# A change to a kernel

A Trainium2 kernel in Tile for eight cores. Each change is traced through the code before it is run; then its result is given, and at the end why.

## The reference

~~~python
import jax
import jax.numpy as jnp
from jax import lax
import numpy as np
D_MODEL = 1024
BATCH = 1
SEQ = 512
DEPTH = 2
CHUNK = 64
N_META = 16
N_HEADS_A = 8
HEAD_DIM = 64
D_A = N_HEADS_A * HEAD_DIM
N_IDX_HEADS = 8
IDX_DIM = HEAD_DIM
TOPK_MAX = 256
POOL_WINDOWS = (2, 4, 8, 16)
N_POOL_GROUPS = len(POOL_WINDOWS)
D_B = D_MODEL // 2
POOL_GROUP_DIM = D_B // N_POOL_GROUPS
Q_BLOCK = 128
ROPE_THETA = 10000.0
EPS = 1e-6
NEG_INF = -1e30
IN_WIDTHS = (D_A, HEAD_DIM, HEAD_DIM, D_A, D_B, D_B, N_IDX_HEADS * IDX_DIM, IDX_DIM, N_IDX_HEADS, 2 * D_MODEL)
D_IN = sum(IN_WIDTHS)
kernel_name = 'hybrid_dsa_pool_gated_block'
def rms_norm(x, g):
    xf = x.astype(jnp.float32)
    y = xf * lax.rsqrt(jnp.mean(xf * xf, axis=-1, keepdims=True) + EPS)
    return (y * g.astype(jnp.float32)).astype(x.dtype)
def rope_tables(length, dim):
    inv_freq = 1.0 / (ROPE_THETA ** (jnp.arange(0, dim, 2, dtype=jnp.float32) / dim))
    ang = jnp.arange(length, dtype=jnp.float32)[:, None] * inv_freq[None, :]
    ang = jnp.concatenate([ang, ang], axis=-1)
    return jnp.cos(ang), jnp.sin(ang)
def apply_rope(x, cos, sin):
    half = x.shape[-1] // 2
    xf = x.astype(jnp.float32)
    rot = jnp.concatenate([-xf[..., half:], xf[..., :half]], axis=-1)
    return (xf * cos + rot * sin).astype(x.dtype)
def chunk_id(pos):
    return jnp.where(pos < N_META, 0, 1 + (pos - N_META) // CHUNK)
def indexer_sparse_attention(q, k, v, q_idx, k_idx, w_idx, k_top):
    B, T = q.shape[0], q.shape[1]
    n_blk = -(-T // Q_BLOCK)
    t_pad = n_blk * Q_BLOCK
    def to_blocks(a):
        a = jnp.pad(a, [(0, 0), (0, t_pad - T)] + [(0, 0)] * (a.ndim - 2))
        return jnp.moveaxis(a.reshape((B, n_blk, Q_BLOCK) + a.shape[2:]), 1, 0)
    key_chunk = chunk_id(jnp.arange(T))
    query_chunk = chunk_id(jnp.arange(t_pad)).reshape(n_blk, Q_BLOCK)
    k_idx_f = k_idx.astype(jnp.float32)
    idx_scale = (N_IDX_HEADS ** -0.5) * (IDX_DIM ** -0.5)
    attn_scale = HEAD_DIM ** -0.5
    gather = jax.vmap(lambda table, ids: table[ids])
    def one_block(args):
        qb, qib, wib, qcb = args
        s = jnp.einsum('bqhd,bkd->bqhk', qib.astype(jnp.float32), k_idx_f)
        score = jnp.einsum('bqhk,bqh->bqk', jax.nn.relu(s), wib.astype(jnp.float32) * idx_scale)
        visible = key_chunk[None, :] <= qcb[:, None]
        score = jnp.where(visible[None], score, NEG_INF)
        _, sel = lax.top_k(score, k_top)
        valid = key_chunk[sel] <= qcb[None, :, None]
        kg = gather(k, sel)
        vg = gather(v, sel)
        logits = jnp.einsum('bqhd,bqkd->bqhk', qb, kg).astype(jnp.float32) * attn_scale
        logits = jnp.where(valid[:, :, None, :], logits, NEG_INF)
        p = jax.nn.softmax(logits, axis=-1).astype(vg.dtype)
        return jnp.einsum('bqhk,bqkd->bqhd', p, vg)
    out = lax.map(one_block, (to_blocks(q), to_blocks(q_idx), to_blocks(w_idx), query_chunk))
    return jnp.moveaxis(out, 0, 1).reshape(B, t_pad, N_HEADS_A, HEAD_DIM)[:, :T]
def multiscale_pool(u, pool_w, pool_b, pool_s):
    B, T, C = u.shape
    G = POOL_GROUP_DIM
    uf = u.astype(jnp.float32)
    cs = jnp.concatenate([jnp.zeros((B, 1, C), jnp.float32), jnp.cumsum(uf, axis=1)], axis=1)
    t1 = jnp.arange(1, T + 1, dtype=jnp.float32)
    means = []
    for g, w in enumerate(POOL_WINDOWS):
        csg = cs[..., g * G:(g + 1) * G]
        lag = jnp.concatenate([jnp.zeros((B, w, G), jnp.float32), csg[:, :T + 1 - w]], axis=1)
        cnt = jnp.minimum(t1, float(w))
        means.append((csg[:, 1:] - lag[:, 1:]) / cnt[None, :, None])
    pooled = (jnp.concatenate(means, axis=-1) - uf).astype(u.dtype).reshape(B, T, N_POOL_GROUPS, G)
    mixed = jnp.einsum('btgc,gcd->btgd', pooled, pool_w) + pool_b.reshape(N_POOL_GROUPS, G)
    return mixed.reshape(B, T, C) * pool_s
def hybrid_layer(x, norm_g, w_in, qn_g, kn_g, pool_w, pool_b, pool_s, w_a, w_b, w_out, cos, sin, k_top):
    B, T, _ = x.shape
    h = rms_norm(x, norm_g)
    proj = jnp.einsum('btd,de->bte', h, w_in)
    q, k, v, gate_a, u_b, gate_b, q_idx, k_idx, w_idx, merge = jnp.split(
        proj, np.cumsum(IN_WIDTHS)[:-1].tolist(), axis=-1)
    cos_h, sin_h = cos[:, None, :], sin[:, None, :]
    q = apply_rope(rms_norm(q.reshape(B, T, N_HEADS_A, HEAD_DIM), qn_g), cos_h, sin_h)
    k = apply_rope(rms_norm(k, kn_g), cos, sin)
    q_idx = apply_rope(q_idx.reshape(B, T, N_IDX_HEADS, IDX_DIM), cos_h, sin_h)
    k_idx = apply_rope(k_idx, cos, sin)
    attn = indexer_sparse_attention(q, k, v, q_idx, k_idx, w_idx, k_top).reshape(B, T, D_A)
    y_a = jnp.einsum('bte,ed->btd', attn * jax.nn.silu(gate_a), w_a)
    pooled = multiscale_pool(u_b, pool_w, pool_b, pool_s)
    y_b = jnp.einsum('bte,ed->btd', pooled * jax.nn.silu(gate_b), w_b)
    g_a, g_b = jnp.split(jax.nn.sigmoid(merge), 2, axis=-1)
    return x + jnp.einsum('btd,de->bte', g_a * y_a + g_b * y_b, w_out)
def setup_float32(seed: int = 0) -> dict:
    key = jax.random.key(0)
    ks = jax.random.split(key, 12)
    def nrm(k, shape, scale):
        return scale * jax.random.normal(k, shape, jnp.float32)
    return {
        'x': nrm(ks[0], (BATCH, SEQ, D_MODEL), 1.0),
        'meta_tokens': nrm(ks[1], (N_META, D_MODEL), 1.0),
        'norm_gain': 1.0 + nrm(ks[2], (DEPTH, D_MODEL), 0.05),
        'w_in': nrm(ks[3], (DEPTH, D_MODEL, D_IN), D_MODEL ** -0.5),
        'q_norm_gain': 1.0 + nrm(ks[4], (DEPTH, HEAD_DIM), 0.05),
        'k_norm_gain': 1.0 + nrm(ks[5], (DEPTH, HEAD_DIM), 0.05),
        'pool_w': nrm(ks[6], (DEPTH, N_POOL_GROUPS, POOL_GROUP_DIM, POOL_GROUP_DIM), POOL_GROUP_DIM ** -0.5),
        'pool_b': nrm(ks[7], (DEPTH, D_B), 0.02),
        'pool_scale': 1.0 + nrm(ks[8], (DEPTH, D_B), 0.1),
        'w_branch_a': nrm(ks[9], (DEPTH, D_A, D_MODEL), D_A ** -0.5),
        'w_branch_b': nrm(ks[10], (DEPTH, D_B, D_MODEL), D_B ** -0.5),
        'w_out': nrm(ks[11], (DEPTH, D_MODEL, D_MODEL), D_MODEL ** -0.5),
    }
def reference_float32(x, meta_tokens, norm_gain, w_in, q_norm_gain, k_norm_gain, pool_w, pool_b, pool_scale,
              w_branch_a, w_branch_b, w_out):
    B, S, _ = x.shape
    k_top = min(TOPK_MAX, S // 4)
    meta = jnp.broadcast_to(meta_tokens.astype(x.dtype)[None], (B, N_META, D_MODEL))
    h = jnp.concatenate([meta, x], axis=1)
    T = S + N_META
    cos, sin = rope_tables(T, HEAD_DIM)
    for l in range(DEPTH):
        h = hybrid_layer(h, norm_gain[l], w_in[l], q_norm_gain[l], k_norm_gain[l], pool_w[l], pool_b[l],
                         pool_scale[l], w_branch_a[l], w_branch_b[l], w_out[l], cos, sin, k_top)
    return h[:, N_META:]
_drawn_inputs = setup_float32
def setup_float32(seed=0):
    import zlib
    import numpy as np
    out = dict(_drawn_inputs(seed))
    spreads = {}
    factors = {'q_norm_gain': 8.0, 'k_norm_gain': 8.0, 'pool_b': 6.016}
    for name, (base, spread) in spreads.items():
        noise = np.random.default_rng([zlib.crc32(name.encode()), seed]).standard_normal(out[name].shape)
        drawn = base * np.exp(spread * noise) if base else spread * noise
        out[name] = jnp.asarray(drawn.astype(out[name].dtype))
    for name, factor in factors.items():
        out[name] = (out[name] * factor).astype(out[name].dtype)
    return out
def setup_inputs():
    return {k: jnp.asarray(v).astype(jnp.bfloat16) for k, v in setup_float32(0).items()}
def reference(**inputs):
    out = reference_float32(**{k: v.astype(jnp.float32) for k, v in inputs.items()})
    return jax.tree.map(lambda v: v.astype(jnp.bfloat16), out)
~~~

## The kernel

This version passes the check below. Parts that the changes do not touch are left out, as marked.

~~~python
import ml_dtypes
import numpy as np
from concourse import mybir
import concourse.bass as bass
from concourse.dve_ops import TENSOR_TENSOR_REDUCE_ADD_MIN
BF = mybir.dt.bfloat16
F16 = mybir.dt.float16
F32 = mybir.dt.float32
F32R = mybir.dt.float32r
A = mybir.AluOpType
AF = mybir.ActivationFunctionType
GROUPS = [list(range(8))]
NT = 80
EPS = 1e-6
NR = 11
def input_shard_spec():
# ... lines 17 to 23 stand in the diff
        cos, sin = np.cos(ang).astype(np.float32).T, np.sin(ang).astype(np.float32).T
        tab[c, :, 0:80] = np.concatenate([cos, cos, cos, cos], 0)
        tab[c, :, 80:160] = np.concatenate([sin, sin, sin, sin], 0)
        for half in range(2):
            own = (64 * np.arange(8)[:, None] + 32 * half + np.arange(32)[None, :]).reshape(-1)
# ... lines 29 to 36 stand in the diff
    pair = (q[:, None] == q[None, :]).astype(np.float32)
    rot = np.zeros((128, 128), np.float32)
    for b in (0, 64):
        for d in range(32):
            rot[b + d + 32, b + d] = -1.0
            rot[b + d, b + d + 32] = 1.0
    rotd = np.zeros((128, 128), np.float32)
    rotd[0:64, 0:64] = rotd[0:64, 64:128] = rot[0:64, 0:64]
    sel_a, sel_b = pair.copy(), pair.copy()
    sel_a[64:], sel_b[:64] = 0.0, 0.0
    swd = np.zeros((128, 128), np.float32)
    swd[0:64] = sel_a[0:64][np.arange(64) ^ 32]
    return np.concatenate([ident, sel_a, rot, rotd, swd, sel_b], 1).astype(ml_dtypes.bfloat16)
def _pool_table():
    inv = np.zeros((4, 16), np.float32)
    for g, w in enumerate((2, 4, 8, 16)):
        inv[g] = w / np.minimum(np.arange(1, 17), w)
    return np.broadcast_to(inv.reshape(1, 64), (128, 64)).astype(np.float32)
def kernel(tc, ins, outs):
# ... lines 56 to 60 left out
    pid_sp = nc.sync.partition_id()
    pid_g = nc.gpsimd.partition_id()
    with (
        tc.sbuf_pool(name="const", bufs=1) as cst,
# ... lines 65 to 68 left out
        tc.psum_pool(name="lg", bufs=2) as plg,
        tc.manual_schedule(),
    ):
        V, S, P, T = nc.vector, nc.scalar, nc.gpsimd, nc.tensor
        w_in = ins["w_in"]
        def pj(shape, dt=F32):
            return ppj.tile(shape, dt, name="pj", tag="pj")
        def lg(shape):
            return plg.tile(shape, F32, name="lg", tag="lg")
        xr = cst.tile([NT, 1024], BF, name="xr")
        nc.sync.dma_start(out=xr[0:64, :], in_=ins["x"][0])
        gb = cst.tile([128, 768], BF, name="gb")
        S.dma_start(out=gb[:], in_=gtab[:, :])
        nc.sync.dma_start(out=xr[64:80, :], in_=ins["meta_tokens"][:, :])
        sv0 = cst.tile([16, 128], BF, name="sv0")
        S.dma_start(out=sv0[:], in_=ins["norm_gain"].rearrange("l (k p) -> (l k) p", p=128))
        sg4 = cst.tile([4, 64], BF, name="sg4")
        def wsrc(l, a, b):
            return w_in[l].rearrange("(k p) n -> p k n", p=128)[:, :, a if b is None else slice(a, b)]
        W = [dict(), dict()]
        def load_w(l, key, gated=True):
            d = W[l]
            def dma(o, i):
                if gated:
                    P.memset(o[0:1, 0, 0:1], 0.0)
                nc.sync.dma_start(out=o, in_=i)
            if key == "I":
                t = wp.tile([128, 8, 584], BF, name="WI")
                dma(t[:, 0:4, :], wsrc(l, 2176, 2760)[:, 0:4, :])
                dma(t[:, 4:8, :], wsrc(l, 2176, 2760)[:, 4:8, :])
            elif key == "Q":
                t = wp.tile([128, 8, 640], BF, name="WQ")
                dma(t[:, :, 512:640], wsrc(l, 512, 640))
                dma(t[:, :, 0:512], wsrc(l, 0, 512))
            elif key == "U":
                t = wp.tile([128, 8, 512], BF, name="WU")
                dma(t[:], wsrc(l, 1152, 1664))
            elif key == "G":
                t = wp.tile([128, 8, 384], BF, name="WG")
                dma(t[:, :, 0:128], wsrc(l, bass.ds(pid_sp * 128 + (pid_sp >> 2) * 512 + 640, 128), None))
                dma(t[:, :, 128:384], wsrc(l, bass.ds(pid_sp * 256 + 2760, 256), None))
            elif key == "A":
                t = wp.tile([128, 4, 1024], BF, name="WA")
                dma(t[:], ins["w_branch_a"][l].rearrange("(k p) n -> p k n", p=128))
            elif key == "B":
                t = wp.tile([128, 4, 1024], BF, name="WB")
                dma(t[:], ins["w_branch_b"][l].rearrange("(k p) n -> p k n", p=128))
            elif key == "O":
                t = wp.tile([128, 8, 1024], BF, name="WO")
                for hf in range(2):
                    s = slice(512 * hf, 512 * hf + 512)
# ... lines 120 to 134 stand in the diff
        invt = cst.tile([128, 64], F32, name="invt")
        onesr = cst.tile([128, 128], F32R, name="onesr")
        V.memset(onesr[:].bitcast(F32), 1.0 / 1024.0)
        blkr = cst.tile([128, 128], F32R, name="blkr")
        V.memset(blkr[:].bitcast(F32), 0.0)
        V.memset(blkr[0:64, 0:64].bitcast(F32), 1.0 / 64.0)
        V.memset(blkr[64:128, 64:128].bitcast(F32), 1.0 / 64.0)
        ones1 = cst.tile([128, 1], F32, name="ones1")
        V.memset(ones1[:], 1.0)
        neg = cst.tile([128, 1], F32, name="neg")
        V.memset(neg[:], -1.0)
        mm = cst.tile([128, 16 * NR - 126], F32, name="mm")
        V.memset(mm[:], -1e29)
        epsc = cst.tile([128, 2], F32, name="epsc")
        V.memset(epsc[:, 0:1], EPS)
        V.memset(epsc[:, 1:2], float(np.log(0.125)))
        zer = cst.tile([128, 512], BF, name="zer")
        V.memset(zer[:], 0.0)
        def pe_busy(n):
            t = lg([128, 512])
# ... lines 155 to 161 left out
        QI = cst.tile([128, 4, 2, 64], F16, name="QI")
        U = cst.tile([128, 4, 112], F32, name="U")
        P.memset(U[:], 0.0)
        send = wk.tile([128, 128], F32, name="send")
        P.memset(send[64:128, 64:96], 0.0)
        idb, sel = gb[:, 0:128], (gb[:, 128:256], gb[:, 640:768])
        gf = cst.tile([128, 640], F32, name="gf")
# ... lines 169 to 171 left out
        cosT, sinT, vmask = ct[:, 0:80], ct[:, 80:160], ct[:, 160:424]
        id16 = cst.tile([128, 128], F16, name="id16")
        vec = cst.tile([128, 40], F32, name="vec")
        ps = pj([128, 16], BF)
# ... lines 176 to 178 left out
        for hf in range(2):
            ps = pj([128, 4, NT], BF)
# ... lines 181 to 185 left out
        g4 = cst.tile([64, 4], F32, name="g4")
        def small_vectors(step):
            if step == 1:
# ... lines 189 to 193 left out
            ps = pj([64, 4], BF)
            T.transpose(ps[:], sg4[:], idb[0:4, 0:4])
            V.tensor_copy(g4[:], ps[:])
        css = []
        def scaled_tables(l):
            cs = cst.tile([128, 4, NT], F32, name=f"cs{l}")
            for i in (1, 0):
                for j, tab in enumerate((cosT, sinT)):
                    col = 32 + 4 * i + 2 * j + l
                    P.tensor_scalar(out=cs[:, 2 * i + j, :], in0=tab, scalar1=vec[:, col : col + 1], scalar2=None, op0=A.mult)
            css.append(cs)
        def bc(ap, n):
# ... lines 206 to 219 stand in the diff
            s = halves[hf]
            S.activation(out=sq[:, s, :], in_=src, func=AF.Square)
            V.tensor_tensor(out=xg[:, s, :], in0=src, in1=vec[:, 8 * l + 4 * hf : 8 * l + 4 * hf + 4].unsqueeze(2).broadcast_to([128, 4, NT]), op=A.mult)
        def norm_tiles():
            sq = wk.tile([128, 8, NT], F32R, name="sq", tag="LS")
            xg = wk.tile([128, 8, NT], F32, name="xg", tag="t25b")
            return sq, xg
        sq, xg = norm_tiles()
        for hf in range(2):
            norm_half(hf, xp[hf][:], 0, sq, xg)
        for l in range(2):
            last = l == 1
            Wl = W[l]
            nt = 64 if last else NT
# ... lines 234 to 239 left out
            S.activation(out=rstd[:], in_=rstd[:], func=AF.Exp, scale=-0.5)
            if l == 0:
                V.tensor_copy(gf[:], gb[:, 0:640])
                V.tensor_copy(id16[:], idb)
                V.tensor_copy(ind[:], idb[0:4, 0:4].unsqueeze(2).broadcast_to([4, 4, NT]))
# ... lines 245 to 247 left out
            for s in halves:
                V.tensor_tensor(out=h32[:, s, :], in0=xg[:, s, :], in1=bc(rstd[:], 4), op=A.mult)
                S.copy(out=hi[:, s, :], in_=h32[:, s, :])
            for s in halves:
                V.tensor_tensor(out=lo[:, s, :], in0=h32[:, s, :], in1=hi[:, s, :], op=A.subtract)
            if l == 0:
                for hf in range(2):
                    S.copy(out=xT[:, halves[hf], :], in_=xp[hf][:])
            hio = wk.tile([128, 8, 64], F16, name="hio")
            P.tensor_copy(hio[:], hi[:, :, 0:64])
# ... lines 258 to 278 left out
            if last:
                ofull = wk.tile([128, 2, 8, 256], BF, name="ofull")
                shared += [ofull[:, 0, :, 0:128], ofull[:, 0, :, 128:256], ofull[:, 1]]
            with tc.collective(replica_groups=GROUPS, shared_outs=shared, sems=len(shared)) as cc:
# ... lines 283 to 285 left out
                S.copy(out=raw[:], in_=ps0[:])
# ... lines 287 to 292 left out
                V.tensor_tensor(out=kr[:, 0, :], in0=psk[:, 0, :], in1=cosT, op=A.mult)
                V.tensor_tensor(out=kr[:, 1, :], in0=psk[:, 1, :], in1=sinT, op=A.mult)
                ks = wk.tile([128, NT], F32, name="ks")
                V.tensor_tensor(out=ks[:], in0=kr[:, 0, :], in1=kr[:, 1, :], op=A.add)
                kir = wk.tile([128, 2, 64], F16, name="kir")
                P.tensor_copy(kir[:, 0, :], ks[:, 0:64])
                P.tensor_tensor(out=kir[:, 1, :], in0=ks[:, 0:64], in1=kir[:, 0, :], op=A.subtract)
                cc.remote_dma_broadcast_einops(KIr, kir[:].rearrange("p j f -> p (j f)"), remote_sem=cc.sems[0], repeat="R p f -> S p R f")
                cc.wait_inc(cc.sems[0], 16, acquire=[KIr])
                cc.remote_dma_broadcast_einops(hall[:].rearrange("p r k f -> p r (k f)"), hio[:].rearrange("p k f -> p (k f)"), remote_sem=cc.sems[1], repeat="R p f -> S p R f")
                cc.wait_inc(cc.sems[1], 16, acquire=[hall[:]])
                P.tensor_copy(KIm[:, 0, :], ks[:, 64:80])
                P.tensor_tensor(out=KIm[:, 1, :], in0=ks[:, 64:80], in1=KIm[:, 0, :], op=A.subtract)
# ... lines 306 to 317 stand in the diff
                        if i is None:
                            nc.sync.dma_start(out=pw[:], in_=ins["pool_w"].rearrange("l g c d -> c (l g) d"))
                        else:
                            nc.sync.dma_start(out=o, in_=i)
                else:
                    load_w(1, "U")
                    load_w(1, "G")
                WU, WG = Wl["U"], Wl["G"]
                qir = wk.tile([128, 4, 64], F32, name="qir")
                qt = wk.tile([128, 2, 4, 64], F32, name="qt")
                def q_half(g):
                    s = slice(2 * g, 2 * g + 2)
                    S.copy(out=qir[:, s, :], in_=psq[g][:, 0])
                    V.tensor_tensor(out=qt[:, 0, s, :], in0=qir[:, s, :], in1=bc(cosT[:, 0:64], 2), op=A.mult)
                def q_rot(g):
                    s = slice(2 * g, 2 * g + 2)
                    T.matmul(psq[g][:, 1].rearrange("p a b -> p (a b)"), lhsT=rot, rhs=qir[:, s, :].rearrange("p a b -> p (a b)"), start=True, stop=True, skip_group_check=True)
                    V.tensor_tensor(out=qt[:, 1, s, :], in0=psq[g][:, 1], in1=bc(sinT[:, 0:64], 2), op=A.mult)
                    V.tensor_tensor(out=qir[:, s, :], in0=qt[:, 0, s, :], in1=qt[:, 1, s, :], op=A.add)
                    S.copy(out=QI[:, s, 0, :], in_=qir[:, s, :])
                    S.copy(out=QI[0:64, s, 1, :], in_=QI[64:128, s, 0, :])
# ... lines 339 to 358 left out
                S.copy(out=wrow[:], in_=psw[:])
                if last:
# ... lines 361 to 370 left out
                S.copy(out=wcol[:], in_=psw[:])
                if last:
                    xrows(1)
                acc_s = {0: vmask}
                def score_mm(h):
                    sp = lg([128, 264]) if h % 3 < 2 else pj([128, 264])
# ... lines 377 to 386 left out
                    if c in acc_s:
                        V.scalar_tensor_tensor(out=Sc[:], in0=R[:], scalar=w, in1=acc_s[c], op0=A.mult, op1=A.add)
                    else:
                        V.tensor_scalar(out=Sc[:], in0=R[:], scalar1=w, scalar2=None, op0=A.mult)
# ... lines 391 to 394 left out
                for h in range(8):
                    score_mm(h)
                    if last and h in (1, 2):
                        S.copy(out=xs[hp[h - 1], :], in_=xrow[h - 1][:].rearrange("p a b -> p (a b)"))
# ... lines 399 to 405 left out
                    elif h == 6:
                        S.copy(out=rawk[:], in_=ps0[:])
                        psv = pj([64, NT])
                        proj(psv[:], cols(WQ, 576, 64), parts=rest)
                Sc = wk.tile([128, 264], F32, name="Sc")
                V.tensor_tensor(out=Sc[:], in0=acc_s[0], in1=acc_s[1], op=A.add)
# ... lines 412 to 416 left out
                S.copy(out=qraw[:], in_=psq2[:, :, 0:nt])
# ... lines 418 to 427 left out
                S.copy(out=send16[0:64, 128:192], in_=psv[:, 0:64])
                S.copy(out=vT[:], in_=psv[:, 64:80])
# ... lines 430 to 432 left out
                psb = pj([128, NT])
                T.matmul(psb[:], lhsT=blkr[:], rhs=ksq[:], start=True, stop=True)
                krs = wk.tile([128, NT], F32, name="krs")
                S.activation(out=krs[:], in_=psb[:], func=AF.Ln, bias=epsc[:, 0:1])
                S.activation(out=krs[:], in_=krs[:], func=AF.Exp, scale=-0.5)
                for p in range(2, 4):
                    proj(psu[:, p, :], cols(WU, 128 * p, 128), parts=rest)
                S.copy(out=send16[:, 192:256].rearrange("p (g t) -> p g t", g=4), in_=psu[:, :, 48:64])
                S.copy(out=RV16[:, 0, 192:256].rearrange("p (g t) -> p g t", g=4), in_=psu[:, :, 64:80])
                S.copy(out=U[:, :, 48:112], in_=psu[:, :, 0:64])
                S.copy(out=U[:, :, 16:32], in_=psu[:, :, 64:80])
                UW = wk.tile([128, 4, NT], F32, name="UW")
                for g in range(4):
                    S.activation(out=UW[:, g, :], in_=psu[:, g, :], func=AF.Copy, scale=float(2 << g))
# ... lines 447 to 449 left out
                def gate_tile(t):
                    ps = pj([128, 512])
                    gate_mm(ps, t, 0)
                    gate_mm(ps, t, 1)
                    return ps
                def sigmoid_steps(out, src, tmp):
                    return (
                        lambda: S.activation(out=tmp, in_=src, func=AF.Exp, scale=-1.0),
                        lambda: S.activation(out=tmp, in_=tmp, func=AF.Ln, bias=1.0),
                        lambda: S.activation(out=out, in_=tmp, func=AF.Exp, scale=-1.0),
                    )
                def sigmoid(out, src, tmp):
                    S.activation(out=tmp, in_=src, func=AF.Exp, scale=-1.0)
                    S.activation(out=tmp, in_=tmp, func=AF.Ln, bias=1.0)
                    S.activation(out=out, in_=tmp, func=AF.Exp, scale=-1.0)
                psx = pj([128, 512])
                psn, gmm = psx[:, 0 : 4 * nt].rearrange("p (a b) -> p a b", a=4), psx[:, 320:368].rearrange("p (a b) -> p a b", a=3)
                T.matmul(psn, lhsT=blkr[:], rhs=qsq[:], start=True, stop=True, skip_group_check=True)
                if not last:
                    for t in range(3):
                        for k in range(8):
                            T.matmul(gmm[:, t, :], lhsT=WG[:, k, 128 * t : 128 * t + 128], rhs=hi[:, k, 64:80], start=k == 0, stop=k == 7, skip_group_check=True)
                rq = wk.tile([128, 4, nt], F32, name="rq")
# ... lines 473 to 482 stand in the diff
                    1: lambda: V.tensor_tensor(out=q1[:, 0], in0=qraw[:], in1=bc(cs[:, 0, 0:nt], 4), op=A.mult),
                    2: lambda: V.tensor_tensor(out=k2[:, 0:2, :], in0=psk[:], in1=cs[:, 2:4, :], op=A.mult),
                    3: lambda: V.tensor_tensor(out=q1[:, 1], in0=psr[:], in1=bc(cs[:, 1, 0:nt], 4), op=A.mult),
                }
                LN = 8 * NR
                LO = 128 - LN
                sw = wk.tile([128, 264], F32, name="sw")
                m8 = wk.tile([128, LN], F32, name="m8")
# ... lines 491 to 499 left out
                P.tensor_tensor(out=k2[:, 2, :], in0=k2[:, 0, :], in1=k2[:, 1, :], op=A.add)
                P.tensor_tensor(out=k2[:, 3, :], in0=k2[:, 2, :], in1=krs[:], op=A.mult)
                P.tensor_copy(send16[:, 0:64], k2[:, 3, 0:64])
                P.tensor_tensor(out=send16[:, 64:128], in0=k2[:, 3, 0:64], in1=send16[:, 0:64], op=A.subtract)
                cc.remote_dma_broadcast_einops(RV[:, 1:9, :], send[:], remote_sem=cc.sems[2], repeat="R p f -> S p R f")
                cc.wait_inc(cc.sems[2], 16, acquire=[RV[:, 1:9, :]])
                load_w(l, "B")
                load_w(l, "A")
                qs = wk.tile([128, 4, nt], F32, name="qs")
                QH = wk.tile([128, 4, 2, 64], F16, name="QH")
                QHm = wk.tile([128, 4, 2, 16], F16, name="QHm")
# ... lines 511 to 516 stand in the diff
                    copy(out=X[:, :, 0, :], in_=qs[:, :, c])
                    copy(out=X[0:64, :, 1, :], in_=X[64:128, :, 0, :])
                def split_lo(X, c):
                    P.tensor_tensor(out=X[64:128, :, 1, :], in0=qs[64:128, :, c], in1=X[64:128, :, 0, :], op=A.subtract)
                    P.tensor_tensor(out=X[64:128, :, 0, :], in0=qs[0:64, :, c], in1=X[0:64, :, 0, :], op=A.subtract)
                split_hi(QH, slice(0, 64))
                split_lo(QH, slice(0, 64))
                AA = wk.tile([128, 13, 112], F32, name="AA")
                a1, a2, a3, a4 = AA[:, 0:4], AA[:, 4:7], AA[:, 8:10], AA[:, 12:13]
                asel = AA[:, 0:13:4]
                def pool_sums(part):
                    if part == 0:
                        P.tensor_copy(U[:, :, 32:48], RV16[:, bass.ds(pid_g, 1), 192:256].rearrange("p o (g t) -> p (o g) t", g=4))
                        P.tensor_tensor(out=a1[:, :, 1:112], in0=U[:, :, 1:112], in1=U[:, :, 0:111], op=A.add)
                        return
                    P.tensor_tensor(out=a2[:, :, 3:112], in0=a1[:, 1:4, 3:112], in1=a1[:, 1:4, 1:110], op=A.add)
                    P.tensor_tensor(out=a3[:, :, 7:112], in0=a2[:, 1:3, 7:112], in1=a2[:, 1:3, 3:108], op=A.add)
                    P.tensor_tensor(out=a4[:, :, 15:112], in0=a3[:, 1:2, 15:112], in1=a3[:, 1:2, 7:104], op=A.add)
                pooled = wk.tile([128, 4, nt], F16, name="pooled")
                def pool_diff():
                    P.tensor_tensor(out=pooled[:, :, 0:64], in0=asel[:, :, 48:112], in1=UW[:, :, 0:64], op=A.subtract)
                    if not last:
                        pmm = wk.tile([128, 4, 16], F32, name="pmm")
                        P.tensor_tensor(out=pmm[:], in0=asel[:, :, 16:32], in1=invc, op=A.mult)
                        P.tensor_tensor(out=pooled[:, :, 64:80], in0=pmm[:], in1=UW[:, :, 64:80], op=A.subtract)
                sga, sgb = rcv[:, 0:4, 0, :], rcv[:, 4:8, 0, :]
                def exchange_gates():
                    cc.remote_dma_broadcast_einops(rcv[:].rearrange("p r t f -> p r (t f)"), snd[:].rearrange("p r t f -> p r (t f)"), remote_sem=cc.sems[3], rearrange="R P S F -> S P R F")
                    cc.wait_inc(cc.sems[3], 16, acquire=[rcv[:]])
                    load_w(l, "O")
                    if l == 0:
                        for key in "IQ":
                            load_w(1, key)
                Vt = wk.tile([128, 5, 2, 64], F16, name="Vt")
                def v_tiles():
                    psv = pj([128, 5, 64])
                    for t in range(4):
                        for j in range(4):
                            T.matmul(psv[32 * j : 32 * j + 32, t, :], lhsT=RV16[0:64, 1 + 4 * (t % 2) + j, 128 + 32 * (t // 2) : 160 + 32 * (t // 2)], rhs=id16[0:64, 0:64], start=True, stop=True, tile_position=(0, 32 * j), skip_group_check=True)
# ... lines 556 to 563 stand in the diff
                    Ls[p] = L[:, 240:768]
                    for o, n, src in (
                        (240, 256, lambda j: RV16[:, 1:9, 64 * j : 64 * j + 32]),
                        (496, 16, lambda j: khm[:, j, :]),
                        (512, 256, lambda j: RV16[:, 1:9, 64 * j + 32 : 64 * j + 64]),
# ... lines 569 to 588 stand in the diff
                def finish_gates():
                    pool_sums(0)
                    P.tensor_tensor(out=snd[:, :, 0, 0:64], in0=th0[:], in1=graw[:], op=A.mult)
                    if not last:
                        P.tensor_copy(snd[:, :, 1:3, 64:80], thm[:, 0, 1:3, :].unsqueeze(1).broadcast_to([128, 8, 2, 16]))
                        P.tensor_tensor(out=snd[:, :, 0, 64:80], in0=thm[:, 0, 0:1, :].broadcast_to([128, 8, 16]), in1=thm[:, 1, 0:1, :].broadcast_to([128, 8, 16]), op=A.mult)
                        split_hi(QHm, slice(64, 80), P.tensor_copy)
                        split_lo(QHm, slice(64, 80))
                    exchange_gates()
# ... lines 598 to 612 stand in the diff
                if last:
                    sg2[2]()
                    finish_gates()
                m8x = wk.tile([128, LN], F32, name="m8x")
                for hf in range(2):
                    V.tensor_copy(m8x[hp[hf], :], m8[hp[1 - hf], :])
                thr = wk.tile([128, 4], F32, name="thr")
                V.tensor_tensor(out=mm[:, 0 : LN - LO + 1], in0=m8[:, LO - 1 : LN], in1=m8x[:, LO - 1 : LN][:, ::-1], op=A.min)
                V.tensor_tensor(out=thr[:, 1:2], in0=m8[:, LN - 1 : LN], in1=m8x[:, LO - 1 : LO], op=A.is_gt)
                V.reduce_max(out=thr[:, 0:1], in_=mm[:], axis=mybir.AxisListType.X)
                if last:
                    po = pj([128, 3, 2, 64])
                    msc = po2 = pj([128, 512])
                    pf = po2[0:1, 128:129]
                else:
# ... lines 628 to 633 stand in the diff
                    for hf in range(2):
                        V.tensor_scalar(out=M[hp[hf], 264 * hf : 264 * hf + 264], in0=Sc[hp[hf], :], scalar1=thr[hp[hf], 0:1], scalar2=-1e30, op0=A.is_lt, op1=A.mult)
                    if flag:
                        V.tensor_copy(fl[:], pf)
                    V.tensor_copy(M[hp[1], 0:264], M[hp[0], 0:264])
                    V.tensor_copy(M[hp[0], 264:528], M[hp[1], 264:528])
                sts, Ps, dgs, PTs = {}, {}, {}, {}
                def ttr_op(p, Lm):
                    V.custom_op(TENSOR_TENSOR_REDUCE_ADD_MIN, out=Lm[:], in0=Ls[p], in1=M[:], s0=3e38, s1=neg[:], accum_out=sts[p][:, 0:1])
                def ttr(p):
# ... lines 644 to 646 left out
                    Ps[p] = wk.tile([128, 528], F16, name=f"P{p}")
                    return lambda: S.activation(out=Ps[p][:], in_=Lm[:], func=AF.Exp, scale=-1.0, bias=st[:, 0:1], accum_out=st[:, 1:2]), Lm
# ... lines 649 to 669 left out
                if not last:
                    po = pj([128, 3, 2, 64])
                    po2 = pj([128, 512])
                if last:
                    psp = po2[:, 256:512].rearrange("p (a b) -> p a b", a=4)
                pom = po2[:, 128:256].rearrange("p (a b c) -> p a b c", a=4, b=2)
                def fill(n):
                    for _ in range(n):
                        T.matmul(po[:].rearrange("p a b c -> p (a b c)"), lhsT=zer[:, 0:128], rhs=zer[:, 0:384], start=True, stop=True, skip_group_check=True)
                if last:
                    fill(3)
                def normalize(out, tot):
                    V.reciprocal(out=tot, in_=tot)
                    V.tensor_scalar(out=out[:], in0=id16[:], scalar1=tot, scalar2=None, op0=A.mult)
                def diag(p):
                    dgs[p] = wk.tile([128, 128], F16, name=f"dg{p}")
                    normalize(dgs[p], sts[p][:, 1:2])
# ... lines 687 to 695 stand in the diff
                    PTs[p] = wk.tile([128, 4, 2, 64], F16, name=f"PT{p}")
                def sm_meta(g):
                    o = po2[0:16, 256:512]
                    for p in (2 * g, 2 * g + 1):
# ... lines 700 to 706 stand in the diff
                        eng(out=PT[:, 0:256], in_=pt[:, 0:256])
                        half(out=PT[:, 256:512], in_=pt[:, 256:512])
                def sm_pv(p):
                    o = po[:, p].rearrange("p a b -> p (a b)") if p < 3 else po2[:, 0:128]
                    for t in range(5):
                        r = slice(0, 16 if t == 4 else 128)
                        x = PTm[:, p] if t == 4 else PTs[p][:, t]
                        T.matmul(o, lhsT=Vt[r, t].rearrange("k a b -> k (a b)"), rhs=x.rearrange("k b c -> k (b c)"), start=t == 0, stop=t == 4, skip_group_check=True)
                vcopy = lambda out, in_: V.tensor_copy(out, in_)
                scopy = lambda out, in_: S.copy(out=out, in_=in_)
# ... lines 717 to 727 left out
                def branch_gate(key, ps, dst, hf):
                    o = (0 if key == "A" else 4) + 2 * hf
                    V.tensor_tensor(out=dst[:, halves[hf], :].rearrange("p (r j) f -> p r j f", j=2), in0=ps[:].rearrange("p (r j) f -> p r j f", j=2), in1=rcv[:, o : o + 2, 1:3, :], op=A.mult)
                def branch(key, src, dst, hf):
                    branch_gate(key, branch_mm(key, src, hf), dst, hf)
                def pool_mix():
                    T.matmul(psp if last else psp[:], lhsT=pbs[:, l, :], rhs=ind[:, :, 0:nt], start=True, stop=False, skip_group_check=True)
                    for g in range(4):
                        T.matmul(psp[:, g, :], lhsT=pws[:, 4 * l + g, :], rhs=pooled[:, g, :], start=False, stop=True, skip_group_check=True)
                za = wk.tile([128, 4, nt], F16, name="za")
                def gate_za(part):
                    for h in range(2):
                        r = hp[h]
                        if part == 0:
                            V.tensor_tensor(out=za[r, 0:3, 0:64], in0=po[r, :, h, :], in1=sga[r, 0:3, 0:64], op=A.mult)
                        elif part == 1:
                            V.tensor_tensor(out=za[r, 3, 0:64], in0=po2[r, 64 * h : 64 * h + 64], in1=sga[r, 3, 0:64], op=A.mult)
                        else:
                            V.tensor_tensor(out=za[r, :, 64:80], in0=pom[r, :, h, :], in1=sga[r, :, 64:80], op=A.mult)
                e0()
                if not last:
                    sg2[2]()
# ... lines 750 to 755 stand in the diff
                e2()
                if last:
                    pool_mix()
                diag(0)
                e3, _ = ttr(3)
                if last:
                    V.tensor_tensor(out=zb[:], in0=psp, in1=sgb, op=A.mult)
                if not last:
                    for p in range(4):
                        for j in range(2):
# ... lines 766 to 786 stand in the diff
                    psp = pj([128, 4, nt])
                    pool_mix()
                    mst = wk.tile([128, 3], F32, name="mst")
                    V.reduce_max(out=mst[:, 0:1], in_=pm_, axis=mybir.AxisListType.X)
                    V.tensor_scalar(out=mst[:, 1:2], in0=mst[:, 0:1], scalar1=-1.0, scalar2=None, op0=A.mult)
                    V.tensor_tensor(out=zb[:], in0=psp[:], in1=sgb, op=A.mult)
                    Pm = wk.tile([128, 16], F16, name="Pm")
                    S.activation(out=Pm[:], in_=pm_, func=AF.Exp, bias=mst[:, 1:2], accum_out=mst[:, 2:3])
                    dm = wk.tile([128, 128], F16, name="dm")
                    normalize(dm, mst[:, 2:3])
                sm_pv(2)
                sm_pv(3)
                gate_za(0)
                gate_za(1)
                if last:
                    bps.append(branch_mm("B", zb, 1))
                else:
# ... lines 804 to 809 stand in the diff
                    bps.append(branch_mm("B", zb, 1))
                for hf in range(2):
                    branch_gate("B", bps[hf], zb2, hf)
                for hf in range(2):
                    branch("A", za, za2, hf)
                    V.tensor_tensor(out=z[:, halves[hf], :], in0=za2[:, halves[hf], :], in1=zb2[:, halves[hf], :], op=A.add)
                if not last:
                    xn = wk2.tile([128, 8, NT], F32, name="xT")
                    sq, xg = norm_tiles()
                    for hf in range(2):
# ... lines 820 to 824 left out
                        V.scalar_tensor_tensor(out=xn[:, halves[hf], :], in0=ps[:], scalar=1.0, in1=xT[:, halves[hf], :], op0=A.mult, op1=A.add)
                        norm_half(hf, xn[:, halves[hf], :], 1, sq, xg)
                    xT = xn
                else:
                    ob = wk.tile([128, 2, 256], BF, name="ob")
                    dst = outs[0][0].rearrange("(r p) (h f) -> h p r f", p=64, h=2)
                    for i, (c0, n) in enumerate(((0, 128), (128, 128), (256, 256))):
# ... lines 832 to 837 left out
                        V.scalar_tensor_tensor(out=o, in0=acc[:, 0:n], scalar=1.0, in1=xs[:, c0 : c0 + n], op0=A.mult, op1=A.add)
# ... lines 839 to 844 left out
~~~

## The check

Each version is built for the chip and then run in the instruction-level simulator with its race detector on. The run must end, and the outputs must be finite and agree with the reference within bounds. A version can fail by a data race, a semaphore race, a deadlock, NaN or inf, wrong values, a read of memory that it has not written, or a refusal by the build. The simulator fills memory that was never written with NaN and refuses most reads of bytes that still belong to an earlier tile. Tile gives a tile its slot at its first write; tiles of one tag take their slots in the order in which the code first writes them, while other ready work may be reordered; a deadlock over slots is found when the kernel is built.

## Change 1, to the kernel above

~~~diff
--- before.py
+++ after.py
@@ -17,7 +17,7 @@
     return {"x": (None, ("core_a", "core_b", "hbm"), None)}
 def _core_tables():
     inv = (1.0 / (np.float32(10000.0) ** (np.arange(0, 64, 2, dtype=np.float32) / np.float32(64)))).astype(np.float32)
-    tab = np.zeros((8, 128, 160 + 264), np.float32)
+    tab = np.zeros((8, 128, 160 + 264 + 1), np.float32)
     for c in range(8):
         pos = np.concatenate([16 + 64 * c + np.arange(64), np.arange(16)]).astype(np.float32)
         ang = (pos[:, None] * inv[None, :]).astype(np.float32)
@@ -29,8 +29,9 @@
             order = (1, -1)[half]
             idx = np.concatenate([16 + own, 8 * half + np.arange(8)][::order])
             vis = np.concatenate([own // 64 <= c, np.ones(8, bool)][::order])
-            tab[c, 64 * half : 64 * half + 64, 160:] = np.where(vis, -(idx * 1e-30), -1e30)[None, :]
-    return tab.reshape(8 * 128, 424)
+            tab[c, 64 * half : 64 * half + 64, 160:424] = np.where(vis, -(idx * 1e-30), -1e30)[None, :]
+        tab[c, :, 424] = c >= 4
+    return tab.reshape(8 * 128, 425)
 def _common_tables():
     ident = np.eye(128, dtype=np.float32)
     q = np.arange(128) % 64
@@ -120,15 +121,15 @@
                     dma(t[:, :, s], ins["w_out"][l].rearrange("(k p) n -> p k n", p=128)[:, :, s])
             d[key] = t
         load_w(0, "I", False)
-        ct = cst.tile([128, 424], F32, name="ct")
+        ct = cst.tile([128, 425], F32, name="ct")
         nc.sync.dma_start(out=ct[:], in_=ctab[bass.ds(pid_sp * 128, 128), :])
         load_w(0, "Q", False)
         P.dma_start(out=sg4[0:2, :], in_=ins["q_norm_gain"][:, :])
         P.dma_start(out=sg4[2:4, :], in_=ins["k_norm_gain"][:, :])
         pw = cst.tile([128, 8, 128], BF, name="pw")
-        psb_ = cst.tile([128, 8, 128], BF, name="psb")
+        ps2 = cst.tile([128, 2], BF, name="ps2")
+        psc = cst.tile([128, 2], F32, name="psc")
         pb4 = cst.tile([4, 2, 128], BF, name="pb4")
-        ps4 = cst.tile([4, 2, 128], BF, name="ps4")
         pws = cst.tile([128, 8, 128], F16, name="pws")
         pbs = cst.tile([4, 2, 128], F16, name="pbs")
         ind = cst.tile([4, 4, NT], F16, name="ind")
@@ -206,14 +207,7 @@
             return ap.unsqueeze(1).broadcast_to([ap.shape[0], n, ap.shape[1]])
         def scale_pool(l):
             for g in range(4):
-                a = psb_[:, 4 * l + g]
-                if l == 0:
-                    S.activation(out=a, in_=a, func=AF.Copy, scale=0.5 / (1 << g))
-                else:
-                    P.tensor_scalar(out=a, in0=a, scalar1=0.5 / (1 << g), scalar2=None, op0=A.mult)
-        def scale_pool_w(l):
-            s = slice(4 * l, 4 * l + 4)
-            P.tensor_tensor(out=pws[:, s], in0=pw[:, s], in1=psb_[:, s], op=A.mult)
+                S.activation(out=pws[:, 4 * l + g], in_=pw[:, 4 * l + g], func=AF.Copy, scale=0.5 / (1 << g))
         halves = [slice(0, 4), slice(4, 8)]
         hp = [slice(0, 64), slice(64, 128)]
         def norm_half(hf, src, l, sq, xg):
@@ -306,12 +300,10 @@
                 if l == 0:
                     load_w(0, "U")
                     load_w(0, "G")
-                    row = lambda nm: ins[nm].rearrange("l c -> (l c)").unsqueeze(0)
                     for o, i in (
+                        (ps2[:], ins["pool_scale"][:, bass.ds((pid_sp & 3) * 128, 128)].rearrange("l c -> c l")),
                         (invt[:], itab[:, :]),
                         (pb4[:], ins["pool_b"].rearrange("l (g d) -> g l d", g=4)),
-                        (ps4[:], ins["pool_scale"].rearrange("l (g d) -> g l d", g=4)),
-                        (psb_[:].rearrange("p a b -> p (a b)"), row("pool_scale").broadcast_to([128, 1024])),
                         (pw[:].rearrange("p a b -> p (a b)"), None),
                     ):
                         P.memset(o[(slice(0, 1),) + (0,) * (len(o.shape) - 2) + (slice(0, 1),)], 0.0)
@@ -473,10 +465,12 @@
                 S.activation(out=rq[:], in_=psn, func=AF.Ln, bias=epsc[:, 0:1])
                 S.activation(out=rq[:], in_=rq[:], func=AF.Exp, scale=-0.5, bias=epsc[:, 1:2])
                 if not last:
+                    P.tensor_scalar(out=psc[:], in0=ps2[:], scalar1=-1.0, scalar2=ct[:, 424:425], op0=A.add, op1=A.mult)
+                    P.tensor_scalar(out=psc[:], in0=psc[:], scalar1=1.0, scalar2=None, op0=A.add)
                     thm = wk.tile([128, 2, 3, 16], F32, name="thm")
-                    S.copy(out=thm[:, 1, 0, :], in_=gmm[:, 0, :])
                     sigmoid(thm[:, 0], gmm, thm[:, 0])
                     scale_pool(0)
+                    S.activation(out=thm[:, 1, 0, :], in_=gmm[:, 0, :], func=AF.Copy, scale=psc[:, l : l + 1])
                 gate0 = gate_tile(0)
                 q1 = wk.tile([128, 2, 4, nt], F32, name="q1")
                 hooks = {
@@ -511,6 +505,8 @@
                 khm = wk.tile([128, 2, 16], F16, name="khm")
                 P.tensor_copy(khm[:, 0, :], k2[:, 3, 64:80])
                 P.tensor_tensor(out=khm[:, 1, :], in0=k2[:, 3, 64:80], in1=khm[:, 0, :], op=A.subtract)
+                if not last:
+                    P.tensor_copy(pbs[:], pb4[:])
                 P.tensor_tensor(out=qs[:], in0=q1[:, 0], in1=q1[:, 1], op=A.add)
                 P.tensor_tensor(out=qs[:], in0=qs[:], in1=rq[:], op=A.mult)
                 def split_hi(X, c, copy=S.copy):
@@ -556,8 +552,8 @@
                     T.matmul(psv[0:16, 4, :], lhsT=vT[0:64, :], rhs=id16[0:64, 0:64], start=True, stop=True, skip_group_check=True)
                     return psv
                 def v_evac(psv):
-                    S.copy(out=Vt[:, 0:4], in_=psv[:, 0:4, :].unsqueeze(2).broadcast_to([128, 4, 2, 64]))
-                    S.copy(out=Vt[0:16, 4], in_=psv[0:16, 4, :].unsqueeze(1).broadcast_to([16, 2, 64]))
+                    V.tensor_copy(out=Vt[:, 0:4], in_=psv[:, 0:4, :].unsqueeze(2).broadcast_to([128, 4, 2, 64]))
+                    V.tensor_copy(out=Vt[0:16, 4], in_=psv[0:16, 4, :].unsqueeze(1).broadcast_to([16, 2, 64]))
                 Ls = {}
                 def logits(p):
                     L = lg([128, 1024])
@@ -569,20 +565,18 @@
                     ):
                         for j in range(2):
                             T.matmul(L[:, o : o + n], lhsT=QH[:, p], rhs=src(j), start=j == 0, stop=j == 1, skip_group_check=True)
+                gate1 = gate_tile(1)
                 if not last:
                     psv = v_tiles()
-                gate1, gate2 = gate_tile(1), gate_tile(2)
+                gate2 = gate_tile(2)
                 if last:
                     psv = v_tiles()
                 logits(0)
-                logits(1)
                 graw = wk.tile([128, 8, 64], F32, name="graw")
                 th0 = wk.tile([128, 8, 64], F32, name="th0")
                 th1 = wk.tile([128, 8, 64], F32, name="th1")
-                S.copy(out=graw[:].rearrange("p a b -> p (a b)"), in_=gate0[:])
-                if not last:
-                    v_evac(psv)
-                for step in sigmoid_steps(th0[:], graw[:], th0[:]):
+                S.activation(out=graw[:].rearrange("p a b -> p (a b)"), in_=gate0[:], func=AF.Copy, scale=psc[:, l : l + 1])
+                for step in sigmoid_steps(th0[:], gate0[:].rearrange("p (r f) -> p r f", r=8), th0[:]):
                     step()
                 def merge_steps(t, ps):
                     return sigmoid_steps(snd[:, :, t, 0:64], ps[:].rearrange("p (r f) -> p r f", r=8), th1[:])
@@ -598,15 +592,9 @@
                     pool_sums(1)
                     pool_diff()
                     if not last:
-                        scale_pool_w(0)
-                        P.tensor_tensor(out=pbs[:], in0=pb4[:], in1=ps4[:], op=A.mult)
                         scaled_tables(1)
-                        scale_pool(1)
-                        scale_pool_w(1)
                 for step in merge_steps(1, gate1):
                     step()
-                if last:
-                    v_evac(psv)
                 sg2 = merge_steps(2, gate2)
                 sg2[0]()
                 sg2[1]()
@@ -628,6 +616,7 @@
                     msc = pj([128, 512])
                     pf, pm_, pst = msc[0:1, 0:1], msc[:, 16:32], msc[0:16, 128:256]
                 T.matmul(pf, lhsT=thr[:, 1:2], rhs=ones1[:], start=True, stop=True, skip_group_check=True)
+                logits(1)
                 M = wk.tile([128, 528], BF, name="M")
                 fl = wk.tile([1, 1], mybir.dt.int32, name="fl")
                 def mask(flag=False):
@@ -687,9 +676,7 @@
                 PTm = wk.tile([16, 4, 2, 64], F16, name="PTm")
                 pts = {}
                 def sm_tr(p):
-                    if p % 2 == 0:
-                        pts[p // 2] = lg([128, 2, 512])
-                    pt = pts[p // 2][:, p % 2]
+                    pts[p] = pt = lg([128, 512])
                     for hf in range(2):
                         for i in range(2):
                             T.matmul(pt[:, 256 * hf + 128 * i : 256 * hf + 128 * i + 128], lhsT=Ps[p][:, 272 * hf + 128 * i : 272 * hf + 128 * i + 128], rhs=dgs[p][:], start=True, stop=True, skip_group_check=True)
@@ -700,7 +687,7 @@
                         T.matmul(o[:, 128 * (p % 2) : 128 * (p % 2) + 128], lhsT=Ps[p][:, 256:272], rhs=dgs[p][:], start=True, stop=True, skip_group_check=True)
                     S.copy(out=PTm[:, 2 * g : 2 * g + 2].rearrange("p a b c -> p (a b c)"), in_=o)
                 def sm_evac(p, eng, half=None):
-                    pt, PT = pts[p // 2][:, p % 2], PTs[p][:].rearrange("p a b c -> p (a b c)")
+                    pt, PT = pts[p], PTs[p][:].rearrange("p a b c -> p (a b c)")
                     if half is None:
                         eng(out=PT, in_=pt)
                     else:
@@ -750,6 +737,7 @@
                     finish_gates()
                 logits(2)
                 e1, _ = ttr(1)
+                v_evac(psv)
                 e1()
                 logits(3)
                 e2, _ = ttr(2)
@@ -766,21 +754,23 @@
                             T.matmul(msc[32 * p : 32 * p + 32, 16:32], lhsT=QHm[:, p], rhs=khm[:, j, :], start=j == 0, stop=j == 1, tile_position=(0, 32 * p), skip_group_check=True)
                 e3()
                 fill(1 if last else 3)
+                sm_tr(0)
+                fill(1 if last else 2)
                 diag(1)
-                sm_tr(0)
+                sm_evac(0, vcopy)
                 sm_tr(1)
                 sm_meta(0)
+                fill(1)
                 diag(2)
+                sm_evac(1, scopy)
                 diag(3)
-                sm_evac(0, vcopy)
-                sm_evac(1, scopy)
                 sm_tr(2)
+                sm_evac(2, vcopy)
                 sm_tr(3)
+                sm_meta(1)
+                sm_evac(3, scopy)
                 sm_pv(0)
                 sm_pv(1)
-                sm_evac(2, vcopy)
-                sm_evac(3, scopy)
-                sm_meta(1)
                 if last:
                     bps = [branch_mm("B", zb, 0)]
                 else:
@@ -804,6 +794,7 @@
                     T.matmul(pst, lhsT=Pm[:], rhs=dm[:], start=True, stop=True, skip_group_check=True)
                     PmT = wk.tile([16, 4, 2, 16], F16, name="PmT")
                     S.copy(out=PmT[:].rearrange("p a b c -> p (a b c)"), in_=pst)
+                    scale_pool(1)
                     bps = [branch_mm("B", zb, 0)]
                     T.matmul(pom, lhsT=Vt[0:16, 4].rearrange("k a b -> k (a b)"), rhs=PmT[:], start=True, stop=True, skip_group_check=True)
                     gate_za(2)
~~~

### Trace

1. Inventory, in diff order.
 - `_core_tables`: table 425 wide; `tab[c, :, 424] = c >= 4`; mask slice ends at 424.
 - const tiles: `ct` [128,425]; `psb_`, `ps4` removed; `ps2` [128,2] BF and `psc` [128,2] F32 added.
 - `scale_pool`: ACT writes `pws` from `pw`; `scale_pool_w` removed.
 - DMA list: `ps2` load with a core-dependent column; two loads removed.
 - Layer 0: two Pool ops form `psc`; `thm[:, 1, 0, :]` scaled by it.
 - `pbs` becomes a copy of `pb4`.
 - `v_evac` moves to V.
 - gate1/psv/gate2 order (tag pj) changes; `logits(1)` (tag lg) moves; `graw` is scaled; `th0` reads `gate0`.
 - Removals in `finish_gates`; both early `v_evac` calls removed.
 - `logits(1)` goes after the `pf` matmul.
 - `sm_tr`: one lg tile [128,512] per p.
 - `v_evac` after `ttr(1)`; softmax tail reordered; `scale_pool(1)` after `PmT`.

2. Does the algebra hold? The reference forms `(einsum + pool_b) * pool_s * silu(gate_b)`. G loads gate columns from `pid*128 + (pid>>2)*512 + 640`: core 0 gives 640 (gate_a), core 3 gives 1024, core 4 gives 512+512+640 = 1664, and gate_b starts at 1152+512 = 1664. Core 7 gives 2048, group 3. `(pid_sp & 3) * 128` gives 0 for core 4 and 384 for core 7, the same channels. `psc` = (ps2-1)*flag+1: 1 on cores 0-3, pool_scale on 4-7. The factor now travels in `snd`, and `sgb` multiplies `psp` at the receiver. `pws` keeps 0.5/(1<<g) = 1/2, 1/4, 1/8, 1/16, undoing `UW`'s `2 << g`; the bias needs no scale. The old factor is gone from both weights and bias, so it is applied once.

3. Is sigmoid fed a scaled input? `th0` reads `gate0[:]`, unscaled; `graw` holds the scaled value. For meta rows `sigmoid(thm[:, 0], gmm, thm[:, 0])` reads unscaled PSUM and only `thm[:, 1, 0]` is scaled. The product is `thm[:,0,0]*thm[:,1,0]`. Values agree.

4. New operands. `ps2` is loaded with "l c -> c l": 2-byte runs, 256 descriptors, slow but below any limit the Trainium skill gives. Its memset index is `(slice(0,1), slice(0,1))` for a 2-D tile, legal. `invt`, listed next, is handled as before. The source offset is an SP register used on an SP queue. Whether the builder objects to a strided last dimension is not shown; the skill only calls it one descriptor per element. `psc` uses an immediate and an F32 [128,1] pointer on Pool, all SBUF. ACT's `scale=psc[:, l : l + 1]` is a per-partition pointer, which the Trainium skill's ScalarE page allows. Written once in layer 0 and living in `const`, it is still valid at l = 1.

5. Can Pool or ACT stall forever on the new loads? Pool's `psc` waits on the `ps2` DMA, whose gating memset is earlier on Pool; SP ahead of it holds U and G, gated likewise by earlier memsets. `scale_pool(0)` on ACT waits on `pw`, gated by an earlier memset too. No edge runs back to later ACT work.

6. Who writes `pws` and `pbs` before use? `pws[:, 0:4]` by `scale_pool(0)` before layer 0's `pool_mix`; `pws[:, 4:8]` by `scale_pool(1)`, before layer 1. `pbs` covers both layers in one copy. No remaining line names `psb_` or `ps4` among those printed.

7. Slots of tag pj. lg tiles of 1024 F32 take two banks, two of them four banks; four remain for pj at most (the pool's line is left out, so four is assumed). Layer 0: when `gate0` is written, `psx`, `psk`, `psr` may be live. `gate1`, `psv` and `gate2` find slots as `psx` is freed once `rq` and `thm` have read it on ACT, and as hooks 2 and 3 free `psk` and `psr` on V. Those hooks need no later PE work. Now gate0, gate1, psv, gate2 are live. `msc` waits for `gate0`, freed by ACT's `graw` and first Exp; `po` and `po2` take gate1 and gate2, freed by `merge_steps` and `sg2[0]`, ACT lines ahead of `e0()`. Does `psp` then find a slot while `msc`, `po`, `po2` are live? It needs `psv`, freed by `v_evac` on V after `ttr(1)`, which comes before `ttr(2)` and needs no `psp`. It closes.

8. Layer 1: gate0, gate1, gate2, psv live; `po2` and `po` take gate0's and gate1's slots. `branch_mm`'s body is left out; if it takes pj, gate2's and psv's are free by then. No cycle.

9. Slots of tag lg, two deep. Printed order: logits 0, 1, 2, 3, then pts 0..3. Logits 2 needs `ttr(0)`; logits 3 needs `ttr(1)`; pts0 needs `ttr(2)`; pts1 needs `ttr(3)`; pts2 needs `sm_evac(0)` on V; pts3 needs `sm_evac(1)` on ACT. V order: ttr3, diag1, evac0, diag2, diag3, evac2. evac0 waits for PE's `sm_tr(0)`, which needs only diag0 and Ps0. `sm_tr(1)` needs diag1, ahead of evac0. evac2 waits for `sm_tr(2)`, which needs evac0 and diag2, both earlier on V. ACT: meta0 copy, evac1, meta1 copy, evac3; `sm_tr(3)` needs evac1 and diag3. Each wait points backwards.

10. Does `logits(1)` after `pf` close a loop? `pf` waits on `thr` from V's top-k, which reads `m8` in SBUF. `ttr(1)` reads `Ls[1]` only later. No loop.

11. PSUM contents. The fills write `po` before `sm_pv(0)`, whose first matmul has start=True. `sm_meta(1)` rewrites po2 columns 256:512 after the S.copy of group 0, a dependency Tile tracks; in the last layer `psp` there was read for `zb` before. `sm_pv(3)` clears bits of the bank, not data, as the Trainium skill's PSUM page states. `pts` shrink to one bank: columns up to 256+128+128 = 512 fit.

12. `v_evac` on V: `psv[:, 0:4]` is fully written (j 0..3 by t 0..3), and slice 4 is read on 16 partitions only. One PSUM input, SBUF output. `Vt` is first read by `sm_pv(0)`, later. Keyword `out=`/`in_=` is already used with `tensor_copy`.

13. A form question: `pt = pts[p]` is now the tile itself and goes to `tensor_copy` and `S.copy` with no `[:]`, where it was a slice. `psp if last else psp[:]` shows the author's habit of slicing. No printed line shows a bare tile being refused, so this stays a residual build risk, as does the strided load.

14. Space: removing `psb_` (2048 bytes) and `ps4` outweighs the added columns.

15. Weighing: values, slots and orders close. The riskiest new access is the long-lived `psv`, closed by `v_evac(psv)` between `ttr(1)` and `ttr(2)`. The expected outcome is a pass; a build refusal over the bare tile or the strided load comes next.

Verdict before the run: it passes the check (chance of passing: 75 in 100).

### Result

The version passed the check.

## Why change 1 passed

A near version gave wrong values:

~~~text
AssertionError: relative error 3.375506e-01 > 2e-2
assert 0.33755064366697274 < 0.02
~~~

From that version to this one:

~~~diff
--- before.py
+++ after.py
@@ -756,8 +756,10 @@
                 fill(1 if last else 3)
                 sm_tr(0)
+                fill(1 if last else 2)
                 diag(1)
                 sm_evac(0, vcopy)
                 sm_tr(1)
                 sm_meta(0)
+                fill(1)
                 diag(2)
                 sm_evac(1, scopy)
@@ -770,5 +772,4 @@
                 sm_pv(0)
                 sm_pv(1)
-                fill(1)
                 if last:
                     bps = [branch_mm("B", zb, 0)]
~~~

The easiest place to break is the attention output in `po`. `fill` is written as PE filler, but it is a real matmul: `T.matmul(po[:]..., lhsT=zer[:, 0:128], rhs=zer[:, 0:384], start=True, stop=True...)`. It covers all 3 × 2 × 64 = 384 columns of `po`. By the PSUM rule of the Trainium skill, a matmul marked first overwrites its outputs, so each fill puts zeros over head pairs 0, 1 and 2.

In this version every printed fill stands before `sm_pv(0)`. The new ones follow `sm_tr(0)` and `sm_meta(0)`. Each `sm_pv` then opens with `start=t == 0`, so the zeros are replaced by products.

The near version kept `fill(1)` after `sm_pv(0)` and `sm_pv(1)`. That wiped pairs 0 and 1. `sm_pv(2)` rewrote pair 2, pair 3 lies in `po2`, and `gate_za(0)` then read zeros for two of its three pairs. The fill and the products are both TensorE matmuls, which write in queue order, so there was no race, only finite wrong values: `relative error 3.375506e-01 > 2e-2`. The message names no line. The near diff does: it only removes that fill and adds two earlier ones, and the run then passes.

On a chip. No chip run of this version is shown, and a pass in the simulator leaves that open.

The trace in hindsight. Step 11 decided it: "The fills write `po` before `sm_pv(0)`, whose first matmul has start=True." That is what did not hold in the near version.

One false step, harmless: step 9 says `sm_tr(0)` "needs only diag0 and Ps0". Its `pts[0]` also needs an lg slot, the one that `ttr(2)` frees, as the same step had listed; `ttr(2)` is earlier on V, so no loop arises.

The pass settles step 13's doubt over the bare tile `pts[p]` and step 4's over the strided `ps2` load for the build. Steps 7 and 8 rested on an assumed four pj slots and on the left-out `branch_mm`.

To carry over. When filler matmuls are added or moved, check that none that writes a live PSUM tile with `start=True` stands between the matmuls that produce its result and the read of that result.
